# A change to a kernel

A Trainium2 kernel in raw Bass. Each change is traced through the code before it is run; then its result is given, and at the end why.

## The inputs

From the reference program:

~~~python
D_MODEL = 1024
BATCH = 1
SEQ = 256
DEPTH = 2
GRID_W = 64
CTX_LEN = 256
CHUNK = 128
ROWS_PER_CHUNK = CHUNK // GRID_W
A_GROUPS = 4
A_DIM = 128
A_WIDTH = A_GROUPS * A_DIM
B_HEADS = 4
B_DIM = 128
B_WIDTH = B_HEADS * B_DIM
MIX_WIDTH = A_WIDTH + B_WIDTH
REC_HEADS = 8
REC_DK = 128
REC_DV = 128
REC_WIDTH = REC_HEADS * REC_DV
SCAN_CHUNK = 64
D_FF = 2816
N_EXPERTS = 8
TOP_K = 2
D_EXPERT = 3584
EPS = 1e-6
F_FLOOR = 1e-30
kernel_name = 'hybrid_fourier_gmlp_hgrn2_moe_dit'
_drawn_inputs = setup_inputs
def setup_inputs(seed: int = 0) -> dict:
    key = jax.random.key(seed)
    ks = jax.random.split(key, 24)
    n_even = (DEPTH + 1) // 2
    n_odd = DEPTH // 2
    def nrm(k, shape, scale):
        return jax.random.normal(k, shape, jnp.float32) * scale
    def gain(k, shape, noise=0.02):
        return 1.0 + nrm(k, shape, noise)
    return {
        'x': nrm(ks[0], (BATCH, SEQ, D_MODEL), 1.0),
        'c': nrm(ks[1], (BATCH, D_MODEL), 1.0),
        'ctx': nrm(ks[2], (BATCH, CTX_LEN, D_MODEL), 1.0),
        'c_ctx': nrm(ks[3], (D_MODEL,), 1.0),
        'w_ada': nrm(ks[4], (DEPTH, D_MODEL, 6 * D_MODEL), 0.5 * D_MODEL ** -0.5),
        'b_ada': nrm(ks[5], (DEPTH, 6 * D_MODEL), 0.02),
        'norm_mix': gain(ks[6], (DEPTH, D_MODEL)),
        'norm_ffn': gain(ks[7], (DEPTH, D_MODEL)),
        'norm_out': gain(ks[8], (D_MODEL,)),
        'w_in_even': nrm(ks[9], (n_even, D_MODEL, A_WIDTH + 2 * B_WIDTH), D_MODEL ** -0.5),
        'gmlp_w': nrm(ks[10], (n_even, B_HEADS, CHUNK, CHUNK), 0.5 * CHUNK ** -0.5),
        'gmlp_b': gain(ks[11], (n_even, B_HEADS, CHUNK)),
        'w_out_even': nrm(ks[12], (n_even, MIX_WIDTH, D_MODEL), MIX_WIDTH ** -0.5),
        'w_in_odd': nrm(ks[13], (n_odd, D_MODEL, 5 * REC_WIDTH), D_MODEL ** -0.5),
        'rec_lb': gain(ks[14], (n_odd, 2, REC_WIDTH), 0.1),
        'rec_norm': gain(ks[15], (n_odd, REC_WIDTH)),
        'w_out_odd': nrm(ks[16], (n_odd, REC_WIDTH, D_MODEL), REC_WIDTH ** -0.5),
        'ffn_w1': nrm(ks[17], (n_even, D_MODEL, D_FF), D_MODEL ** -0.5),
        'ffn_w3': nrm(ks[18], (n_even, D_MODEL, D_FF), D_MODEL ** -0.5),
        'ffn_w2': nrm(ks[19], (n_even, D_FF, D_MODEL), D_FF ** -0.5),
        'router_w': nrm(ks[20], (n_odd, D_MODEL, N_EXPERTS), D_MODEL ** -0.5),
        'moe_w1': nrm(ks[21], (n_odd, N_EXPERTS, D_MODEL, D_EXPERT), D_MODEL ** -0.5),
        'moe_w3': nrm(ks[22], (n_odd, N_EXPERTS, D_MODEL, D_EXPERT), D_MODEL ** -0.5),
        'moe_w2': nrm(ks[23], (n_odd, N_EXPERTS, D_EXPERT, D_MODEL), D_EXPERT ** -0.5),
    }
def setup_inputs(seed=0):
    import zlib
    import numpy as np
    out = dict(_drawn_inputs(seed))
    spreads = {}
    factors = {'ctx': 8.0,
     'c_ctx': 8.0,
     'norm_mix': 6.547,
     'norm_ffn': 10.754,
     'norm_out': 9.193,
     'gmlp_b': 6.526,
     'rec_norm': 25.106}
    for name, (base, spread) in spreads.items():
        noise = np.random.default_rng([zlib.crc32(name.encode()), seed]).standard_normal(out[name].shape)
        drawn = base * np.exp(spread * noise) if base else spread * noise
        out[name] = jnp.asarray(drawn.astype(out[name].dtype))
    for name, factor in factors.items():
        out[name] = (out[name] * factor).astype(out[name].dtype)
    return out
~~~

## The kernel

This version passes the check below. Parts that the changes do not touch are left out, as marked.

~~~python
from contextlib import ExitStack
import numpy as np
import concourse.bass as bass
from concourse import mybir
F32 = mybir.dt.float32
F32R = mybir.dt.float32r
U8 = mybir.dt.uint8
U32 = mybir.dt.uint32
I32 = mybir.dt.int32
ALU = mybir.AluOpType
ACT = mybir.ActivationFunctionType
AX = mybir.AxisListType
P = 128
D = 1024
KT = D // P
N_LAT = 256
N_CTX = 256
NT = N_LAT + N_CTX
# ... lines 19 to 23 left out
HG = 2
NG = HEADS // HG
G_UNITS = 10
# ... lines 27 to 34 left out
BANK = 512
UNIT = 1024
R = 6
LEAD = 5
FF_COLS = 256
FF_IT = D_FF // FF_COLS
# ... lines 41 to 43 left out
UP_UNITS = CB * 8
EXP_UNITS = UP_UNITS + EXP_KT
U_IN_EVEN = 0
U_OUT_EVEN = U_IN_EVEN + 12
U_FFN = U_OUT_EVEN + 8
U_IN_ODD = U_FFN + FF_IT * 6
U_OUT_ODD = U_IN_ODD + 40
U_MOE = U_OUT_ODD + 8
C_ID, C_ONE, C_IOTA, C_TRI, C_SEL = 0, 128, 256, 384, 512
# ... lines 53 to 64 left out
V_C, V_CC, V_NMIX, V_NFFN, V_NOUT, V_LB, V_RNORM, V_ROWS = 0, 8, 16, 32, 48, 56, 72, 80
SH_M, SC_M, G_M, SH_F, SC_F, G_F = range(6)
# ... lines 67 to 69 left out
MASK_F = 4096
VEC_ROWS, B_ROWS = 12544, 12672
STATS = 13056
# ... lines 73 to 78 stand in the diff
G_LAT = HG * N_LAT
R_KF, R_T, R_KB, R_LF, R_LB, R_V, R_Q, R_G = (G_LAT * k for k in (0, 2, 4, 6, 8, 10, 12, 13))
R_SET = 14 * G_LAT
X_ACC, X_HID, X_SIL, X_Y, X_OUT = 0, 2048, 2560, 3072, 4096
SLOTS = 128
HALF = SLOTS // 2
X_G, X_SPR, X_YS, X_HS, X_SS = 4096, 4608, 5120, 5632, 5888
M_RING = 14
# ... lines 87 to 94 left out
FIXED = len(KINDS)
# ... lines 96 to 102 left out
W_KEY, W_SORT, W_ORD, W_CNT, W_CAP, W_SEL, W_PRE, W_PICK, W_OVER, W_TMP, W_LEFT, W_COMB = (
# ... lines 104 to 124 left out
UNITS = unit_order()
# ... lines 126 to 134 left out
def constants():
# ... lines 136 to 146 left out
    scale = 1.0 / np.sqrt(N_LAT * P)
# ... lines 148 to 159 left out
def build(nc, x, c, ctx_in, c_ctx, w_ada, b_ada, norm_mix, norm_ffn, norm_out, w_in_even, gmlp_wt, gmlp_b,
# ... lines 161 to 163 left out
    with es:
        def sb(name, shape, dt=F32):
            return es.enter_context(nc.sbuf_tensor(name, shape, dt))
        def sem(name):
            return es.enter_context(nc.semaphore(name))
# ... lines 169 to 171 left out
        xT = sb("xT", [P, KT, NT])
        h_hi = sb("h_hi", [P, KT * NT], F32R)
        h_lo = sb("h_lo", [P, KT * NT], F32R)
        s_hi = sb("s_hi", [P, 3072], F32R)
        s_lo = sb("s_lo", [P, 3072], F32R)
# ... lines 177 to 179 left out
        vT = sb("vT", [P, V_ROWS])
        bT = sb("bT", [P, 96])
        cond = sb("cond", [P, KT, 32])
        adaT = sb("adaT", [P, 2, 48, 2])
        coef = sb("coef", [P, KT, 2])
        lb = sb("lb", [P, 16])
# ... lines 186 to 191 stand in the diff
        rt_lo = sb("rt_lo", [P, KT * N_EXP], F32R)
        route = sb("route", [P, LT, 64])
        idx = sb("idx", [P, LT, 8], U32)
        rank = sb("rank", [P, LT, NO_COL + 1])
        comb = sb("comb", [P, LT, NO_COL + 1])
        trips = sb("trips", [P, T_EXPERT + NO_COL], I32)
# ... lines 198 to 207 left out
        ps = es.enter_context(nc.psum_tensor("ps", [P, 8, BANK], F32))
        ident = con[:, C_ID:C_ID + P]
        ones = con[:, C_ONE:C_ONE + P]
        iota = con[:, C_IOTA:C_IOTA + P]
        tri = con[:, C_TRI:C_TRI + P]
        def ar(at, n):
            return arena[:, at:at + n]
# ... lines 215 to 218 left out
        def hh(kt, a=0, b=NT):
            return h_hi[:, kt * NT + a:kt * NT + b]
        def hl(kt, a=0, b=NT):
            return h_lo[:, kt * NT + a:kt * NT + b]
# ... lines 223 to 227 left out
        hi_done, lo_done, pe_used = sem("hi_done"), sem("lo_done"), sem("pe_used")
# ... lines 229 to 231 left out
        cond_zero, cond_rdy, dve_seq = sem("cond_zero"), sem("cond_rdy"), sem("dve_seq")
        lb_dif, lb_exp = sem("lb_dif"), sem("lb_exp")
        ada_in = [sem(f"ada_in{k}") for k in range(A_SLOTS)]
# ... lines 235 to 240 stand in the diff
        dft_mm, dft_out, y_mm = sem("dft_mm"), sem("dft_out"), sem("y_mm")
        y32_done, yhi_done, ylo_done = sem("y32_done"), sem("yhi_done"), sem("ylo_done")
        resid = sem("resid")
        up_silu, hid_done = sem("up_silu"), sem("hid_done")
        hidhi, hidlo = sem("hidhi"), sem("hidlo")
# ... lines 246 to 317 left out
        def _(sp):
# ... lines 319 to 405 left out
            def moe_free(n):
# ... lines 407 to 411 left out
                else:
                    tau, part, v = UNITS[n - M_RING]
# ... lines 414 to 444 left out
        def _(pe):
            def three(dst, s_h, s_l, m_h, m_l, start, stop, **kw):
                pe.matmul(dst, s_h, m_h, start=start, stop=False, **kw)
                pe.matmul(dst, s_l, m_h, start=False, stop=False, **kw)
                return pe.matmul(dst, s_h, m_l, start=False, stop=stop, **kw)
            def unit(u, plus=0):
                pe.wait_ge(lo_done, plus + (u + 1))
                return w_hi[:, slot(u), :], w_lo[:, slot(u), :]
            def ada_unit(a, bank, start, stop):
                pe.wait_ge(ada_in[a % A_SLOTS], 16 * (a // A_SLOTS + 1))
                w = ada_slot(a)
                for j in range(4):
                    m = pe.matmul(ps[32 * j:32 * j + 32, bank, :], cond[:, a % KT, :], w[:, j * BANK:(j + 1) * BANK],
                                  start=start, stop=stop, skip_group_check=True)
                m.then_inc(ada_used, 1)
            def ada_pick(t, bank):
                pe.wait_ge(ada_row, t + 1)
                for q in range(4):
# ... lines 463 to 475 stand in the diff
            pe.transpose(ps[:, 0, 128:224], ar(B_ROWS, P)[0:96, :], con[0:96, C_ID:C_ID + 96]).then_inc(vec_tr, 1)
            pe.wait_ge(x_in, 16 * TT)
# ... lines 478 to 493 left out
            for blk, bank in ((0, 0), (1, 4)):
                for k in range(4):
                    hi, lo = unit(u)
# ... lines 497 to 514 left out
            for k in range(4):
                hi, lo = unit(u)
# ... lines 517 to 563 left out
            for h in range(B_H):
                for t in range(TT):
                    m = pe.matmul(ps[:, 4 + h, t * P:(t + 1) * P], ar(M_V + t * BANK + h * P, P),
                                  ar(M_GW + h * P, P), start=(t == 0), stop=False, skip_group_check=True)
                    m = pe.matmul(ps[:, 4 + h, t * P:(t + 1) * P], con[32:33, C_ONE:C_ONE + P],
                                  gb_row[:, h * P:(h + 1) * P], start=False, stop=(t == TT - 1),
# ... lines 570 to 600 stand in the diff
                    bank = 4 * (it % 2)
                    if it == 0:
                        pe.wait_ge(ada_done, 3)
                    if half == 1 and it < first + 2:
                        pe.wait_ge(resid, (12, 16)[it % 2])
                    elif it >= 2:
                        pe.wait_ge(hid_done, it - 1)
                    spare = 4 * ((it + 1) % 2)
                    for w in range(2):
                        if w == 1 and it in (2, 4, 8):
                            pe.wait_ge(ada_half, {2: 3, 4: 4, 8: 5}[it])
                        if w == 1 and it in (3, 5, 9):
                            pe.wait_ge(ada_row, {3: 4, 5: 5, 9: 6}[it])
                        if w == 1 and it in (4, 10):
                            pe.wait_ge(ada_done, {4: 4, 10: 6}[it])
                        for k in range(2):
                            hi, lo = unit(u)
                            for kk in range(4):
                                kt = 4 * k + kk
                                if it == 0 and w == 0:
                                    pe.wait_ge(h_done, KT + kt + 1)
# ... lines 622 to 625 left out
                            m.then_inc(pe_used, 1)
                            u += 1
                            if u - 1 - U_FFN in A_FFN:
# ... lines 629 to 631 left out
                                ada_unit(a, spare + 3, first_unit, w == 1 and k == 1)
                            if it in (3, 5, 9) and w == 1 and k == 0:
                                pe.wait_ge(hid_done, it)
                                ada_pick({3: 3, 5: 4, 9: 5}[it], spare + 2)
                last = first + count - 1
# ... lines 637 to 643 stand in the diff
                    for n in order:
                        if f == 0 and n == order[4]:
                            pe.wait_ge(hid_done, last + 1)
                        m = three(ps[:, n, :], hi[:, n * P:(n + 1) * P], lo[:, n * P:(n + 1) * P],
# ... lines 648 to 654 stand in the diff
                    if part == 0 and g > 0:
                        pe.wait_ge(v_rdy, g)
                    if part == 1 and g > 0:
                        pe.wait_ge(g_rdy, g)
                    if part == 2:
# ... lines 660 to 662 left out
                hi, lo = unit(U_IN_ODD + G_UNITS * g + k)
                for kk in range(4):
                    kt = 4 * half + kk
                    if g == 0 and part == 0:
                        pe.wait_ge(h_done, 2 * KT + kt + 1)
# ... lines 668 to 674 left out
                    for n in range(HG):
# ... lines 676 to 679 left out
                        else:
                            m = three(ps[:, part - 1, n * 256:(n + 1) * 256], hi[:, a:b], lo[:, a:b],
                                      hh(kt, 0, N_LAT), hl(kt, 0, N_LAT), kt == 0 and n == 0,
                                      kt == KT - 1 and n == HG - 1, skip_group_check=True)
                m.then_inc(pe_used, 1)
            def out_odd(k, blk):
                hi, lo = unit(U_OUT_ODD + 2 * k + blk)
# ... lines 687 to 700 stand in the diff
                if n == 0:
                    pe.wait_ge(b_rdy, g + 1)
                    if g > 0:
# ... lines 704 to 710 left out
                for seg in range(2):
                    for h in range(HG):
                        at = h * N_LAT + seg * P
                        dst = ps[:, 6 - n % 2, (seg * HG + h) * P:(seg * HG + h + 1) * P]
# ... lines 715 to 731 left out
            def outputs(g):
# ... lines 733 to 739 left out
                for h in range(HG):
                    dst = ps[:, 7, h * 256:(h + 1) * 256]
# ... lines 742 to 756 left out
            def diagonal(g):
# ... lines 758 to 762 left out
                for seg in range(2):
                    for h in range(HG):
                        dst = ps[:, 5, (seg * HG + h) * P:(seg * HG + h + 1) * P]
# ... lines 766 to 779 left out
            for g in range(-1, NG + 1):
                rec, end = 0 <= g < NG, g > 0
                for k in range(G_UNITS):
# ... lines 783 to 790 left out
                    if k == 3 and end:
                        pe.wait_ge(o_sq, g)
                        pe.matmul(ps[:, 7, :], ones, o_part(g - 1, 1), start=True, stop=True).then_inc(o_sum, 1)
# ... lines 794 to 801 left out
                    elif g < NG - 1:
                        project(g + 1, k)
                    elif g == NG - 1 and OUT_SLOT <= k < OUT_SLOT + 6:
# ... lines 805 to 811 stand in the diff
                for t in range(LT):
                    m = three(ps[:, 2 * t, 0:N_EXP], hh(kt, t * P, (t + 1) * P), hl(kt, t * P, (t + 1) * P),
                              rt_hi[:, kt * N_EXP:(kt + 1) * N_EXP], rt_lo[:, kt * N_EXP:(kt + 1) * N_EXP],
# ... lines 815 to 870 left out
            def scatter(kind, n, half, adds, last_s=None):
# ... lines 872 to 880 left out
                if kind == "s" and n == s_index(Q_TURN):
                    for k in range(4):
                        dst = ps[:, 6 + k // 2, k % 2 * 256:k % 2 * 256 + 256]
# ... lines 884 to 891 left out
                for k in range(4):
                    dst = ps[:, 6 + k // 2, k % 2 * 256:k % 2 * 256 + 256]
# ... lines 894 to 908 left out
            def spread_strips(q):
                for t in range(LT):
                    hot = onehot_s[:, t, q * QUART:(q + 1) * QUART].bitcast(F32)
                    for j in range(4):
                        pe.matmul(ps[j * QUART:(j + 1) * QUART, 7, t * P:(t + 1) * P], hot, ident, start=True, stop=True,
                                  skip_group_check=True)
# ... lines 915 to 920 left out
            def moe_turn(kind, tau, m, s, prev, adds, nxt):
# ... lines 922 to 929 left out
                def old_outputs(v):
                    if v in places:
                        x = places.index(v)
                        what, half = steps[x]
# ... lines 934 to 1033 left out
                for cb in range(CB):
                    if has_m:
                        pe.wait_ge(et_lo, m * CB + cb + 1)
                        for kt in range(4 * cb, 4 * cb + 4):
                            hi, lo = m_unit(UP_UNITS + kt)
# ... lines 1039 to 1084 left out
            last = adds_before(FIXED - 1) // 2
# ... lines 1086 to 1104 left out
        def _(act):
            split = [0]
            def hi(o):
# ... lines 1108 to 1110 left out
                else:
                    act.wait_ge(*moe_seen(M_ORDER[o - U_MOE]))
                    src = moe_slot(M_ORDER[o - U_MOE])
                if o >= R:
                    act.wait_ge(pe_used, o - R + 1)
                act.activation(w_hi[:, o % R, :], src, ACT.Copy).then_inc(hi_done, 1)
            def split_to(n):
                while split[0] < n:
                    hi(split[0])
                    split[0] += 1
            def ada_top(t, bank):
# ... lines 1122 to 1135 stand in the diff
                               ACT.Sqrt).then_inc(std_done, 1)
            def norm_hi(n, width):
                for kt in range(KT):
                    act.wait_ge(h32_done, KT * n + kt + 1)
                    act.activation(hh(kt, 0, width), ar(NORM_AT[n] + (3 + kt % 4) * NT, width),
                                   ACT.Copy).then_inc(hhi_done, 1)
                    if n == 0 and kt in (4, 6):
                        split_to(split[0] + 1)
            act.wait_ge(vec_out, 1)
            act.wait_ge(cond_zero, 1)
            for s in range(2):
                m = act.activation(cond[:, :, s], vT[:, V_C + s * KT:V_C + (s + 1) * KT], ACT.Silu)
            m.then_inc(cond_rdy, 1)
            act.wait_ge(lb_dif, 1)
            act.activation(lb[:, :], lb[:, :], ACT.Exp).then_inc(lb_exp, 1)
            for kt in range(KT):
# ... lines 1152 to 1158 stand in the diff
            act.activation(ar(ADA_ROW, BANK), ps[:, 1, :], ACT.Copy).then_inc(ada_row, 1)
            norm_hi(0, NT)
            split_to(U_IN_EVEN + 4 + LEAD)
            ada_top(1, 7)
            split_to(U_IN_EVEN + 8 + LEAD)
            act.wait_ge(pe_used, U_IN_EVEN + 8)
# ... lines 1165 to 1167 left out
            act.wait_ge(pe_used, U_IN_EVEN + 12)
            act.wait_ge(mask_rdy, 1)
            for n in range(4):
                act.activation(ar(M_V + n * BANK, BANK), ps[:, n, :], ACT.Gelu).then_inc(v_out, 1)
# ... lines 1172 to 1180 left out
            for g in range(4):
                act.wait_ge(y_mm, g + 1)
                act.activation(hh(g), ps[:, g, :], ACT.Copy).then_inc(yhi_done, 1)
# ... lines 1184 to 1193 stand in the diff
                act.activation(s_hi[:, f % 6 * NT:(f % 6 + 1) * NT], ar(F_HID + f * NT, NT), ACT.Copy).then_inc(hidhi, 1)
            u = U_FFN
            for first, count in FF_HALF:
                for it in range(first, first + count):
                    if it == first + count - 1:
                        act.wait_ge(hid_done, first + 2)
# ... lines 1200 to 1203 left out
                    act.wait_ge(pe_used, u)
# ... lines 1205 to 1208 left out
                    if it in (1, 3, 7):
                        ada_top({1: 3, 3: 4, 7: 5}[it], 4 * ((it + 1) % 2) + 3)
                act.wait_ge(hid_done, first + count)
# ... lines 1212 to 1223 stand in the diff
                    act.wait_ge(o_mm, p - 1)
                act.activation(by_head(base(p) + (R_LF, R_LB)[d]),
                               ps[:, 2 * d:2 * d + 2, :].rearrange("p h (s t) -> p h s t", s=2),
                               ACT.Copy).then_inc(z_out, 1)
            def gate_soft(p):
                for d in range(2):
                    act.wait_ge(z_abs, 2 * p + d + 1)
                    act.activation(gate_temp(p, d), gate_temp(p, d), ACT.Exp).then_inc(z_exp, 1)
                for d in range(2):
                    act.wait_ge(z_exp, 2 * p + d + 1)
                    act.activation(gate_temp(p, d), gate_temp(p, d), ACT.Ln, bias=1.0).then_inc(soft_rdy, 1)
# ... lines 1235 to 1259 left out
            for g in range(-1, NG + 1):
                p, rec, end, proj = g + 1, 0 <= g < NG, g > 0, g < NG - 1
                for k in range(G_UNITS):
# ... lines 1263 to 1294 left out
                    if k == 6 and proj:
                        act.wait_ge(pe_used, U_IN_ODD + G_UNITS * p + 6)
                        act.activation(ar(base(p) + R_V, TT * HG * P), ps[:, 0:2, :], ACT.Copy).then_inc(v_rdy, 1)
                        gate_soft(p)
                        if p == 0:
                            act.activation(lnlb[:, :], lb1[:, :], ACT.Ln).then_inc(lnlb_in, 1)
                    if k == 8 and proj:
                        act.wait_ge(lnlb_rdy, 1)
# ... lines 1303 to 1314 stand in the diff
            for part in (s_hi, s_lo):
                for t in range(LT):
                    for kq in range(2):
                        act.wait_ge(tk_mm, n + 1)
                        act.activation(part[:, t * D + kq * BANK:t * D + (kq + 1) * BANK], ps[:, 4 + n % 4, :],
                                       ACT.Copy).then_inc(tk_out, 1)
                        n += 1
            def gather_hi(m):
                act.wait_ge(ga_mm, tally(m, 1, 1))
                act.activation(s_hi[:, 2048:3072], ps[:, 0:2, :], ACT.Copy).then_inc(ga_hi, 1)
            def gathered_s(s, bank):
                act.wait_ge(sx_ga, tally(s, 1, 1))
                act.activation(ar(X_G, KT * HALF), ps[:, bank, :], ACT.Copy).then_inc(sx_g, 1)
# ... lines 1328 to 1334 left out
            def turned_s(s, cb, bank, quart):
                act.wait_ge(sx_mm, tally(s, CB, cb + 1))
                dst = hidden_s[:, cb * 4 * HALF:(cb + 1) * 4 * HALF]
                if quart:
                    dst = dst.rearrange("p (j q c) -> p q j c", j=4, q=2)
                    out_of = ps[:, bank, 0:256].rearrange("p (q j c) -> p q j c", q=2, j=4)
                else:
                    dst = dst.rearrange("p (j q c) -> p q j c", j=2, q=2)
                    out_of = ps[:, bank, 0:256].rearrange("p (q j c) -> p q j c", q=2, j=2)
                act.activation(dst, out_of, ACT.Copy).then_inc(sx_t, 1)
            def moe_turn(kind, tau, m, s, prev, nxt):
                has_m, has_s, both, quart = kind != "S", kind != "M", kind in ("Q", "P"), kind == "Q"
                prev_kind, prev_m, prev_s = prev
                for v in range(EXP_UNITS):
# ... lines 1349 to 1352 left out
                    if v % 8 == 0 and 8 <= v <= UP_UNITS:
                        cb = v // 8 - 1
                        if has_m:
                            act.wait_ge(pe_used, U_MOE + m * EXP_UNITS + v)
                            bank = cb % 2 if both else 2 * (cb % 2)
# ... lines 1358 to 1404 left out
        def _(dve):
# ... lines 1406 to 1411 left out
            def lo(o):
# ... lines 1413 to 1416 left out
            def split_to(n):
                while split[0] < n:
                    lo(split[0])
                    split[0] += 1
            def ada_sum(t, bank):
                dve.wait_ge(ada_used, KT * (t + 1))
                dve.wait_ge(ada_half, t)
                dve.tensor_tensor(ar(ADA_ROW, BANK), ar(ADA_ROW, BANK), ps[:, bank, :], ALU.add).then_inc(ada_row, 1)
            def ada_cols(t, bank):
                layer, third = t // 3, t % 3
                dve.wait_ge(ada_sel, t + 1)
                dst = adaT[:, layer, 16 * third:16 * (third + 1), :].rearrange("p (j q) s -> p j q s", j=4)
                add = bias[:, layer, 16 * third:16 * (third + 1), :].rearrange("p (j q) s -> p j q s", j=4)
                src = ps[:, bank, 0:32].rearrange("p (q j s) -> p j q s", q=4, j=4)
                for s in range(2):
                    m = dve.tensor_tensor(dst[:, :, :, s], src[:, :, :, s], add[:, :, :, s], ALU.add)
                m.then_inc(ada_done, 1)
            def norm_var(n, width):
                inv = ar(NORM_AT[n] + 2 * NT, width)
                dve.wait_ge(sq_mm, KT * (n + 1))
                dve.tensor_scalar(inv, ps[:, 3, 0:width], 1.0 / D, EPS, ALU.mult, ALU.add).then_inc(var_done, 1)
                dve.wait_ge(std_done, n + 1)
                link(dve.reciprocal(inv, inv))
            def norm_dve(n, width, layer, gain, sh, sc, streams):
                base = NORM_AT[n]
                inv = ar(base + 2 * NT, width)
                for s in range(2):
                    m = dve.scalar_tensor_tensor(coef[:, :, s], adaT[:, layer, sc * KT:(sc + 1) * KT, s], 1.0,
                                                 vT[:, gain + layer * KT:gain + (layer + 1) * KT], ALU.add, ALU.mult)
                link(m)
                def lo_h(kt):
                    dve.wait_ge(hhi_done, KT * n + kt + 1)
                    dve.tensor_tensor(hl(kt, 0, width), ar(base + (3 + kt % 4) * NT, width),
                                      hh(kt, 0, width).bitcast(F32), ALU.subtract).then_inc(h_done, 1)
                for kt in range(KT):
                    if kt >= 2:
                        lo_h(kt - 2)
                    if kt >= 4:
                        dve.wait_ge(h_done, KT * n + kt - 3)
                    t = ar(base + (3 + kt % 4) * NT, width)
                    link(dve.tensor_tensor(t, xT[:, kt, 0:width], inv, ALU.mult))
                    for s in range(streams):
                        a, b = s * N_LAT, (s + 1) * N_LAT
                        m = dve.tensor_scalar(t[:, a:b], t[:, a:b], coef[:, kt, s:s + 1],
                                              adaT[:, layer, sh * KT + kt, s:s + 1], ALU.mult, ALU.add)
                    m.then_inc(h32_done, 1)
                    if n == 0 and kt in (6, 7):
# ... lines 1464 to 1469 stand in the diff
                    m = dve.scalar_tensor_tensor(xT[:, kt, a:b], src[:, a:b],
                                                 adaT[:, layer, gate * KT + kt, s:s + 1], xT[:, kt, a:b],
                                                 ALU.mult, ALU.add)
                m.then_inc(resid, 1)
            dve.wait_ge(con_in, 16)
            dve.memset(eps[:, :], EPS)
# ... lines 1476 to 1480 left out
            bias = bT[:, :].rearrange("p (l v) -> p l v", l=2).unsqueeze(3).broadcast_to([P, 2, 48, 2])
            lbv = vT[:, V_LB:V_LB + 16]
            dve.tensor_tensor(lb[:, :], lbv, lbv, ALU.subtract).then_inc(lb_dif, 1)
# ... lines 1484 to 1511 left out
            dve.tensor_scalar(rs[:, :], mv[:, :, 1], EPS, None, ALU.add).then_inc(lnv, 1)
            dve.wait_ge(lns, 1)
            link(dve.reciprocal(rs[:, :], rs[:, :]))
            for k in range(16):
                vt = ar(M_V + k * P, P)
                dve.tensor_scalar(vt, vt, mv[:, k, 0:1], rs[:, k:k + 1], ALU.subtract, ALU.mult).then_inc(ln_done, 1)
            for g in range(4):
                dve.wait_ge(yhi_done, g + 1)
                dve.tensor_tensor(hl(g), ps[:, g, :], hh(g).bitcast(F32), ALU.subtract).then_inc(ylo_done, 1)
            for h in range(4):
                dve.wait_ge(y_mm, 4 + h + 1)
                if h >= 2:
                    dve.wait_ge(ylo_done, 4 + h - 1)
                dve.tensor_tensor(ar(M_TMP + h % 2 * NT, NT), ps[:, 4 + h, :], ar(M_U + h * NT, NT),
                                  ALU.mult).then_inc(y32_done, 1)
# ... lines 1527 to 1546 stand in the diff
                dve.tensor_tensor(s_lo[:, sl], ar(F_HID + f * NT, NT), s_hi[:, sl].bitcast(F32),
                                  ALU.subtract).then_inc(hidlo, 1)
            u = U_FFN
            for half, (first, count) in enumerate(FF_HALF):
                for it in range(first, first + count):
# ... lines 1552 to 1563 left out
                                      ALU.mult).then_inc(hid_done, 1)
                    if it in (2, 4, 8):
                        ada_sum({2: 3, 4: 4, 8: 5}[it], 4 * ((it + 1) % 2) + 3)
# ... lines 1567 to 1581 stand in the diff
                    dve.wait_ge(rlo_done, (p - 1) * HG)
                z = ar(base(p) + (R_LF, R_LB)[d], 2 * G_LAT)
                dve.scalar_tensor_tensor(gate_temp(p, d), z, -1.0, z, ALU.mult, ALU.min).then_inc(z_abs, 1)
            def gate_logs(p, d):
# ... lines 1586 to 1589 left out
                dve.scalar_tensor_tensor(kfl, lfl, 0.0, gate_temp(p, d), ALU.max, ALU.add).then_inc(soft_out, 1)
                dve.wait_ge(soft_out, 2 * p + d + 1)
                dve.scalar_tensor_tensor(lfl, lfl, 0.0, gate_temp(p, d), ALU.min, ALU.subtract).then_inc(s_log, 1)
# ... lines 1593 to 1651 left out
            for g in range(-1, NG + 1):
                p, rec, end, proj = g + 1, 0 <= g < NG, g > 0, g < NG - 1
                for k in range(G_UNITS):
# ... lines 1655 to 1673 left out
                    if k == 5 and end:
                        for h in range(HG):
                            n = (g - 1) * HG + h
                            dve.wait_ge(rhi_done, n + 1)
                            dve.tensor_tensor(s_lo[:, n * N_LAT:(n + 1) * N_LAT], lat(base(g - 1) + R_T)[:, h, :],
                                              s_hi[:, n * N_LAT:(n + 1) * N_LAT].bitcast(F32),
                                              ALU.subtract).then_inc(rlo_done, 1)
# ... lines 1681 to 1688 left out
                            dve.tensor_scalar(lnlb[:, :], lnlb[:, :], LN_NONE, None, ALU.max).then_inc(lnlb_rdy, 1)
                    if k == 9 and proj:
                        for d in range(2):
# ... lines 1692 to 1706 stand in the diff
            link(m)
            for t in range(LT):
                m = dve.max(route[:, t, 8:16], route[:, t, 0:8])
# ... lines 1710 to 1714 left out
            dve.tensor_tensor(route[:, :, 50:51], route[:, :, 9:10], route[:, :, 8:9], ALU.subtract).then_inc(rt_dif, 1)
# ... lines 1716 to 1721 left out
            dve.tensor_tensor(route[:, :, 32:40], route[:, :, 18:26], route[:, :, 40:48], ALU.add).then_inc(pick, 1)
# ... lines 1723 to 1745 left out
            def route_sort():
# ... lines 1747 to 1751 left out
                order = ar(W_ORD, LEVELS2)
# ... lines 1753 to 1818 left out
            def one_hots_s(col, first):
                for t in range(LT):
                    dst = onehot_s[:, t, :].rearrange("p (j c) -> p j c", j=2)
# ... lines 1822 to 1973 left out
def kernel(**inputs):
# ... lines 1975 to 1978 left out
    for name in _INS:
# ... lines 1980 to 1984 left out
        args.append(nc.dram_tensor(f"in_{name}", a.shape, mybir.dt.from_np(a.dtype), kind="ExternalInput").ap())
    for name, a in zip(("cst", "msk"), constants()):
        arrays[name] = a
        args.append(nc.dram_tensor(name, a.shape, mybir.dt.from_np(a.dtype), kind="ExternalInput").ap())
    args.append(nc.dram_tensor("out", (1, N_LAT, D), F32, kind="ExternalOutput").ap())
    build(nc, *args)
    return _run(nc, [arrays], core_ids=[0]).results[0]["out"]
~~~

## The check

Each version is built for the chip and then run in the instruction-level simulator with its race detector on. The run must end, and the outputs must be finite and agree with the reference within bounds. A version can fail by a data race, a semaphore race, a deadlock, NaN or inf, wrong values, a read of memory that it has not written, or a refusal by the build. The simulator fills memory that was never written with NaN and refuses most reads of bytes that still belong to an earlier tile.

## Change 1, to the kernel above

~~~diff
--- before.py
+++ after.py
@@ -73,6 +73,9 @@
 GB_ROW = 13312
 ADA_ROW = 13824
 A_SLOT_AT = [(4096, 9728), (6144, 8192), (6144, 8192), (8192, 10240), (8192, 10240), (8192, 10240)]
+NORM_ORDER = [range(KT), (0, 1, 2, 3, 5, 6, 7, 4), (4, 5, 6, 7, 0, 1, 2, 3), range(KT)]
+NORM_BANK = [3, 3, 4, 4]
+NORM_XC = [None, 0, 0, 4096]
 RESID_AT = [0, 0, 16, 24, 32]
 NORM_AT = [6144, 8192, 8192, 8192, 8192]
 F_HID, F_SIL = 0, 6144
@@ -186,6 +189,7 @@
         lb1 = sb("lb1", [P, 16])
         lnlb = sb("lnlb", [P, 16])
         eps = sb("eps", [P, 1])
+        junk = sb("junk", [P, 1])
         scratch = sb("scratch", [P, A_COLS])
         rt32 = sb("rt32", [P, KT * N_EXP])
         rt_hi = sb("rt_hi", [P, KT * N_EXP], F32R)
@@ -235,6 +239,7 @@
         ada_used, ada_half = sem("ada_used"), sem("ada_half")
         ada_row, ada_sel, ada_done = sem("ada_row"), sem("ada_sel"), sem("ada_done")
         sq_done, sq_mm, var_done, std_done = sem("sq_done"), sem("sq_mm"), sem("var_done"), sem("std_done")
+        coef_rdy, bank_done = sem("coef_rdy"), sem("bank_done")
         h32_done, hhi_done, h_done = sem("h32_done"), sem("hhi_done"), sem("h_done")
         a_out, u_out, v_out = sem("a_out"), sem("u_out"), sem("v_out")
         lnv, lns, ln_done = sem("lnv"), sem("lns"), sem("ln_done")
@@ -463,13 +468,11 @@
                     m = pe.matmul(ps[:, bank, 8 * q:8 * q + 8], ar(ADA_ROW + q * P, P), con[:, C_SEL:C_SEL + 8],
                                   start=True, stop=True)
                 m.then_inc(ada_sel, 1)
-            def norm_sum(n, width):
-                if 0 < n < 4:
-                    pe.wait_ge(resid, RESID_AT[n] + (4 if n < 3 else KT))
-                for kt in range(KT):
-                    pe.wait_ge(sq_done, KT * n + kt + 1)
-                    pe.matmul(ps[:, 3, 0:width], ones, ar(NORM_AT[n] + kt % 2 * NT, width),
-                              start=(kt == 0), stop=(kt == KT - 1)).then_inc(sq_mm, 1)
+            def norm_sum(n, width, first=0, last=KT):
+                for i in range(first, last):
+                    pe.wait_ge(sq_done, KT * n + i + 1)
+                    pe.matmul(ps[:, NORM_BANK[n], 0:width], ones, ar(NORM_AT[n] + i % 2 * NT, width),
+                              start=(i == 0), stop=(i == KT - 1)).then_inc(sq_mm, 1)
             pe.wait_ge(con_in, 16)
             pe.wait_ge(vec_in, 16 * 8)
             pe.transpose(ps[:, 0, 0:V_ROWS], ar(VEC_ROWS, P)[0:V_ROWS, :], con[0:V_ROWS, C_ID:C_ID + V_ROWS])
@@ -570,31 +573,48 @@
                                   skip_group_check=True)
                 m.then_inc(y_mm, 1)
             u = U_OUT_EVEN
-            for blk in range(2):
-                bank = 4 * blk
-                for k in range(4):
-                    hi, lo = unit(u)
+            def out_even(n, kk, k, blk, hi, lo):
+                a, b, kt = kk * BANK + n * P, kk * BANK + (n + 1) * P, 2 * k + kk
+                return three(ps[:, 4 * blk + n, :], hi[:, a:b], lo[:, a:b], hh(kt), hl(kt), kt == 0, kt == KT - 1)
+            for k in range(4):
+                hi, lo = unit(u)
+                for kk in range(2):
+                    pe.wait_ge(ylo_done, 2 * k + kk + 1 if k >= 2 else 4)
+                    for n in range(4):
+                        m = out_even(n, kk, k, 0, hi, lo)
+                m.then_inc(pe_used, 1)
+                u += 1
+                if k == 0:
+                    pe.wait_ge(y32_done, 1)
+                ada_unit(2 * KT + 4 + k, 4, k == 0, k == 3)
+            pe.wait_ge(ylo_done, 8)
+            for k in range(2):
+                hi, lo = unit(u)
+                for kk in range(2):
+                    for n in (1, 2, 3, 0):
+                        if k == 0 and kk == 0 and n == 0:
+                            pe.wait_ge(ada_row, 3)
+                        m = out_even(n, kk, k, 1, hi, lo)
+                m.then_inc(pe_used, 1)
+                u += 1
+                if k == 1:
+                    pe.wait_ge(resid, 1)
+                    ada_pick(2, 0)
+            ends = [unit(u), unit(u + 1)]
+            for n in (1, 2, 3, 0):
+                for k in (2, 3):
                     for kk in range(2):
-                        kt = 2 * k + kk
-                        if blk == 0:
-                            pe.wait_ge(ylo_done, kt + 1 if kt >= 4 else 4)
-                        else:
-                            pe.wait_ge(ylo_done, 8)
-                        for n in ((0, 1, 2, 3), (1, 2, 3, 0))[blk]:
-                            if blk == 1 and kt == 0 and n == 0:
-                                pe.wait_ge(ada_row, 3)
-                            a, b = kk * BANK + n * P, kk * BANK + (n + 1) * P
-                            m = three(ps[:, bank + n, :], hi[:, a:b], lo[:, a:b], hh(kt), hl(kt), kt == 0, kt == KT - 1)
-                    m.then_inc(pe_used, 1)
-                    u += 1
-                    if blk == 0:
-                        if k == 0:
-                            pe.wait_ge(y32_done, 1)
-                        ada_unit(2 * KT + 4 + k, 4, k == 0, k == 3)
-                    elif k == 1:
-                        pe.wait_ge(resid, 1)
-                        ada_pick(2, 0)
-            norm_sum(1, NT)
+                        m = out_even(n, kk, k, 1, *ends[k - 2])
+                    if n == 0:
+                        m.then_inc(pe_used, 1)
+                if n != 0:
+                    m.then_inc(bank_done, 1)
+                if n == 1:
+                    pe.wait_ge(resid, 4)
+                    norm_sum(1, NT, 0, 4)
+                if n == 3:
+                    norm_sum(1, NT, 4, 5)
+            norm_sum(1, NT, 5)
             u = U_FFN
             for half, (first, count) in enumerate(FF_HALF):
                 for it in range(first, first + count):
@@ -637,7 +657,8 @@
                 order = [(n + 4 * ((last + 1) % 2)) % KT for n in range(KT)]
                 pe.wait_ge(hid_done, last)
                 pe.wait_ge(ada_done, (5, 6)[half])
-                for f in range(2 * count):
+                by_bank = 3 if half == 1 else 0
+                for f in range(2 * count - by_bank):
                     pe.wait_ge(hidlo, 2 * first + f + 1)
                     hi, lo = unit(u)
                     sl = f % 6 * NT
@@ -648,7 +669,22 @@
                                   s_hi[:, sl:sl + NT], s_lo[:, sl:sl + NT], f == 0, f == 2 * count - 1)
                     m.then_inc(pe_used, 1)
                     u += 1
-            norm_sum(2, NT)
+            ends = []
+            for f in range(2 * count - by_bank, 2 * count):
+                pe.wait_ge(hidlo, 2 * first + f + 1)
+                ends.append((f, f % 6 * NT) + unit(u))
+                u += 1
+            for i, n in enumerate(order):
+                for f, sl, hi, lo in ends:
+                    m = three(ps[:, n, :], hi[:, n * P:(n + 1) * P], lo[:, n * P:(n + 1) * P],
+                              s_hi[:, sl:sl + NT], s_lo[:, sl:sl + NT], False, f == 2 * count - 1)
+                    if i == KT - 1:
+                        m.then_inc(pe_used, 1)
+                if i < KT - 1:
+                    m.then_inc(bank_done, 1)
+                if i >= 2:
+                    norm_sum(2, NT, i - 2, i - 1)
+            norm_sum(2, NT, KT - 2)
             def project(g, k):
                 part, half = k // 2, k % 2
                 if half == 0:
@@ -687,14 +723,23 @@
                 pe.wait_ge(rlo_done, 2 * k + 2)
                 if k == 0 and blk == 0:
                     pe.wait_ge(g_rdy, NG)
+                def part(kk, n):
+                    kt, a, b = 2 * k + kk, kk * BANK + n * P, kk * BANK + (n + 1) * P
+                    dst = ps[:, 2 * blk + n // 2, n % 2 * 256:n % 2 * 256 + 256]
+                    return three(dst, hi[:, a:b], lo[:, a:b], s_hi[:, kt * N_LAT:(kt + 1) * N_LAT],
+                                 s_lo[:, kt * N_LAT:(kt + 1) * N_LAT], kt == 0 and n % 2 == 0,
+                                 kt == KT - 1 and n % 2 == 1, skip_group_check=True)
+                if k == 3:
+                    for n in range(4):
+                        for kk in range(2):
+                            m = part(kk, n)
+                        m.then_inc(bank_done if n < 3 else pe_used, 1)
+                        if 4 * blk + n >= 2:
+                            norm_sum(3, N_LAT, 4 * blk + n - 2, 4 * blk + n - 1)
+                    return
                 for kk in range(2):
-                    kt = 2 * k + kk
                     for n in range(4):
-                        a, b = kk * BANK + n * P, kk * BANK + (n + 1) * P
-                        dst = ps[:, 2 * blk + n // 2, n % 2 * 256:n % 2 * 256 + 256]
-                        m = three(dst, hi[:, a:b], lo[:, a:b], s_hi[:, kt * N_LAT:(kt + 1) * N_LAT],
-                                  s_lo[:, kt * N_LAT:(kt + 1) * N_LAT], kt == 0 and n % 2 == 0,
-                                  kt == KT - 1 and n % 2 == 1, skip_group_check=True)
+                        m = part(kk, n)
                 m.then_inc(pe_used, 1)
             def level(g, n):
                 b, hs = base(g), LEVELS[n]
@@ -805,7 +850,7 @@
                         out_odd((k - OUT_SLOT) // 2, k % 2)
             out_odd(3, 0)
             out_odd(3, 1)
-            norm_sum(3, N_LAT)
+            norm_sum(3, N_LAT, KT - 2)
             pe.wait_ge(rt_rdy, 1)
             for kt in range(KT):
                 pe.wait_ge(h_done, 3 * KT + kt + 1)
@@ -1122,14 +1167,30 @@
                 act.wait_ge(ada_used, KT * t + 4)
                 act.wait_ge(ada_sel, t)
                 act.activation(ar(ADA_ROW, BANK), ps[:, bank, :], ACT.Copy).then_inc(ada_half, 1)
-            def squares(n, width):
+            def square(n, i, width):
+                if i >= 2:
+                    act.wait_ge(sq_mm, KT * n + i - 1)
+                act.activation(ar(NORM_AT[n] + i % 2 * NT, width), xT[:, NORM_ORDER[n][i], 0:width],
+                               ACT.Square).then_inc(sq_done, 1)
+            def norm(n, width, layer, sh, streams):
+                act.wait_ge(coef_rdy, n)
+                for i, kt in enumerate(NORM_ORDER[n]):
+                    act.wait_ge(resid, RESID_AT[n] + i + 1)
+                    square(n, i, width)
+                    for s in range(streams):
+                        act.activation(ar(NORM_XC[n] + kt * width + s * N_LAT, N_LAT), xT[:, kt, s * N_LAT:(s + 1) * N_LAT],
+                                       ACT.Identity, scale=coef[:, kt, s:s + 1])
+                inv = ar(NORM_AT[n] + 2 * NT, width)
+                act.wait_ge(sq_mm, KT * (n + 1))
+                act.activation(inv, ps[:, NORM_BANK[n], 0:width], ACT.Ln, bias=eps[:, 0:1], scale=1.0 / D).then_inc(var_done, 1)
+                act.wait_ge(var_done, n + 1)
+                act.activation(inv, inv, ACT.Exp, scale=-0.5).then_inc(std_done, 1)
                 for kt in range(KT):
-                    if n > 0:
-                        act.wait_ge(resid, RESID_AT[n] + kt + 1)
-                    if n > 0 or kt >= 2:
-                        act.wait_ge(sq_mm, KT * n + kt - 1)
-                    act.activation(ar(NORM_AT[n] + kt % 2 * NT, width), xT[:, kt, 0:width],
-                                   ACT.Square).then_inc(sq_done, 1)
+                    act.wait_ge(h32_done, KT * n + kt + 1)
+                    for s in range(streams):
+                        m = act.activation(hh(kt, s * N_LAT, (s + 1) * N_LAT), ar(NORM_XC[n] + kt * width + s * N_LAT, N_LAT),
+                                           ACT.Identity, bias=adaT[:, layer, sh * KT + kt, s:s + 1])
+                    m.then_inc(hhi_done, 1)
             def norm_std(n, width):
                 act.wait_ge(var_done, n + 1)
                 act.activation(ar(NORM_AT[n] + 2 * NT, width), ar(NORM_AT[n] + 2 * NT, width),
@@ -1152,7 +1213,8 @@
                 act.wait_ge(x_tr, kt + 1)
                 act.activation(xT[:, kt, :], ps[:, (1 + kt) % 8, :], ACT.Copy).then_inc(x_out, 1)
             act.wait_ge(x_out, 8)
-            squares(0, NT)
+            for i in range(KT):
+                square(0, i, NT)
             norm_std(0, NT)
             split_to(2)
             act.wait_ge(ada_used, KT)
@@ -1184,10 +1246,10 @@
             for h in range(4):
                 act.wait_ge(y32_done, h + 1)
                 act.activation(hh(4 + h), ar(M_TMP + h % 2 * NT, NT), ACT.Copy).then_inc(yhi_done, 1)
-            split_to(U_OUT_EVEN + 8 + LEAD)
-            squares(1, NT)
-            norm_std(1, NT)
-            norm_hi(1, NT)
+            split_to(U_FFN + LEAD - 1)
+            act.activation(junk[:, :], eps[:, :], ACT.Ln)
+            norm(1, NT, 0, SH_F, 2)
+            split_to(U_FFN + LEAD)
             def hidden_hi(f, slot_free=0):
                 if slot_free:
                     act.wait_ge(pe_used, slot_free)
@@ -1212,12 +1274,11 @@
                 for f in range(2 * count):
                     if f >= 4:
                         hidden_hi(f, u + f - 6 + 1 if f >= 6 else 0)
-                    split_to(u + f + LEAD)
+                    split_to(min(u + f + LEAD, U_IN_ODD + LEAD - 2))
                 u += 2 * count
+            act.activation(junk[:, :], eps[:, :], ACT.Ln)
+            norm(2, NT, 1, SH_M, 2)
             split_to(U_IN_ODD + LEAD)
-            squares(2, NT)
-            norm_std(2, NT)
-            norm_hi(2, NT)
             def gate_out(p, d):
                 act.wait_ge(pe_used, U_IN_ODD + G_UNITS * p + 2 * d + 2)
                 if p >= 2:
@@ -1303,12 +1364,10 @@
                         for d in range(2):
                             gate_exp(p, d)
                     split_to(units_before(g, k) + 1 + LEAD)
-            split_to(U_OUT_ODD + 8 + LEAD)
-            squares(3, N_LAT)
-            norm_std(3, N_LAT)
-            norm_hi(3, N_LAT)
             act.wait_ge(rt_in, 16)
             act.activation(rt_hi[:, :], rt32[:, :], ACT.Copy).then_inc(rt_hid, 1)
+            split_to(U_OUT_ODD + 8 + LEAD)
+            norm(3, N_LAT, 1, SH_F, 1)
             act.wait_ge(rt_dif, 1)
             act.activation(route[:, :, 50:51], route[:, :, 50:51], ACT.Exp).then_inc(rt_exp, 1)
             n = 0
@@ -1464,6 +1523,28 @@
                         split_to(split[0] + 1)
                 lo_h(KT - 2)
                 lo_h(KT - 1)
+            def norm_coef(layer, gain, sc):
+                for s in range(2):
+                    m = dve.scalar_tensor_tensor(coef[:, :, s], adaT[:, layer, sc * KT:(sc + 1) * KT, s], 1.0,
+                                                 vT[:, gain + layer * KT:gain + (layer + 1) * KT], ALU.add, ALU.mult)
+                m.then_inc(coef_rdy, 1)
+            def norm(n, width, layer, sh, streams):
+                inv = ar(NORM_AT[n] + 2 * NT, width)
+                def low(kt):
+                    dve.wait_ge(hhi_done, KT * n + kt + 1)
+                    for s in range(streams):
+                        a, b = s * N_LAT, (s + 1) * N_LAT
+                        m = dve.scalar_tensor_tensor(hl(kt, a, b), ar(NORM_XC[n] + kt * width + a, N_LAT),
+                                                     adaT[:, layer, sh * KT + kt, s:s + 1], hh(kt, a, b).bitcast(F32),
+                                                     ALU.add, ALU.subtract)
+                    m.then_inc(h_done, 1)
+                dve.wait_ge(std_done, n + 1)
+                for kt in range(KT):
+                    xc = ar(NORM_XC[n] + kt * width, width)
+                    dve.tensor_tensor(xc, xc, inv, ALU.mult).then_inc(h32_done, 1)
+                    if kt:
+                        low(kt - 1)
+                low(KT - 1)
             def add_resid(kt, src, layer, gate, streams):
                 for s in range(streams):
                     a, b = s * N_LAT, (s + 1) * N_LAT
@@ -1527,20 +1608,22 @@
                 dve.wait_ge(yhi_done, 4 + h + 1)
                 dve.tensor_tensor(hl(4 + h), ar(M_TMP + h % 2 * NT, NT), hh(4 + h).bitcast(F32),
                                   ALU.subtract).then_inc(ylo_done, 1)
-            for blk in range(2):
-                split_to(U_OUT_EVEN + 4 * blk + 4 + LEAD)
-                dve.wait_ge(pe_used, U_OUT_EVEN + 4 * (blk + 1))
-                if blk == 0:
-                    ada_sum(2, 4)
-                    dve.wait_ge(ada_done, 2)
-                for n in range(4):
-                    add_resid(4 * blk + n, ps[:, 4 * blk + n, :], 0, G_M, 2)
-                if blk == 0:
-                    split_to(U_OUT_EVEN + 6 + LEAD)
-                    ada_cols(2, 0)
-            norm_var(1, NT)
+            split_to(U_OUT_EVEN + 4 + LEAD)
+            dve.wait_ge(pe_used, U_OUT_EVEN + 4)
+            ada_sum(2, 4)
+            dve.wait_ge(ada_done, 2)
+            for n in range(4):
+                add_resid(n, ps[:, n, :], 0, G_M, 2)
+            split_to(U_OUT_EVEN + 6 + LEAD)
+            ada_cols(2, 0)
             dve.wait_ge(ada_done, 3)
-            norm_dve(1, NT, 0, V_NFFN, SH_F, SC_F, 2)
+            norm_coef(0, V_NFFN, SC_F)
+            split_to(U_FFN + LEAD - 1)
+            for i, n in enumerate((1, 2, 3, 0)):
+                dve.wait_ge(*((bank_done, i + 1) if i < 3 else (pe_used, U_FFN)))
+                add_resid(4 + n, ps[:, 4 + n, :], 0, G_M, 2)
+            norm(1, NT, 0, SH_F, 2)
+            split_to(U_FFN + LEAD)
             def hidden_lo(f, tile):
                 dve.wait_ge(hidhi, tile + 1)
                 sl = slice(f % 6 * NT, (f % 6 + 1) * NT)
@@ -1567,15 +1650,20 @@
                 for f in range(2 * count):
                     if f >= 4:
                         hidden_lo(f, 2 * first + f)
-                    split_to(u + f + LEAD)
+                    split_to(min(u + f + LEAD, U_IN_ODD + LEAD - 2))
                 u += 2 * count
-                split_to(u + LEAD)
-                dve.wait_ge(pe_used, u)
-                for n in range(KT):
-                    add_resid(n, ps[:, n, :], 0, G_F, 2)
-            norm_var(2, NT)
+                if half == 0:
+                    split_to(u + LEAD)
+                    dve.wait_ge(pe_used, u)
+                    for n in range(KT):
+                        add_resid(n, ps[:, n, :], 0, G_F, 2)
             dve.wait_ge(ada_done, 6)
-            norm_dve(2, NT, 1, V_NMIX, SH_M, SC_M, 2)
+            norm_coef(1, V_NMIX, SC_M)
+            for i, n in enumerate(NORM_ORDER[2]):
+                dve.wait_ge(*((bank_done, 3 + i + 1) if i < KT - 1 else (pe_used, U_IN_ODD)))
+                add_resid(n, ps[:, n, :], 0, G_F, 2)
+            norm(2, NT, 1, SH_M, 2)
+            split_to(U_IN_ODD + LEAD)
             def gate_abs(p, d):
                 dve.wait_ge(z_out, 2 * p + d + 1)
                 if d == 0 and p >= 2:
@@ -1692,15 +1780,14 @@
                             gate_floor(p, d)
                             context(p, d)
                     split_to(units_before(g, k) + 1 + LEAD)
-            split_to(U_OUT_ODD + 8 + LEAD)
-            for blk in range(2):
-                dve.wait_ge(pe_used, U_OUT_ODD + 7 + blk)
-                for n in range(4):
-                    add_resid(4 * blk + n, ps[:, 2 * blk + n // 2, n % 2 * 256:n % 2 * 256 + 256], 1, G_M, 1)
-            norm_var(3, N_LAT)
-            norm_dve(3, N_LAT, 1, V_NFFN, SH_F, SC_F, 1)
             dve.wait_ge(rt_hid, 1)
             dve.tensor_tensor(rt_lo[:, :], rt32[:, :], rt_hi[:, :].bitcast(F32), ALU.subtract).then_inc(rt_rdy, 1)
+            split_to(U_OUT_ODD + 8 + LEAD)
+            norm_coef(1, V_NFFN, SC_F)
+            for n in range(KT):
+                dve.wait_ge(*((bank_done, 10 + n // 4 * 3 + n % 4 + 1) if n % 4 < 3 else (pe_used, U_OUT_ODD + 7 + n // 4)))
+                add_resid(n, ps[:, n // 2, n % 2 * 256:n % 2 * 256 + 256], 1, G_M, 1)
+            norm(3, N_LAT, 1, SH_F, 1)
             dve.wait_ge(lg_mm, 1)
             for t in range(LT):
                 m = dve.tensor_copy(route[:, t, 0:8], ps[:, 2 * t, 0:N_EXP])
~~~

### Trace

1. Hunks in order.
- Constants NORM_ORDER, NORM_BANK and NORM_XC; buffer `junk`; semaphores `coef_rdy` and `bank_done`.
- PE `norm_sum`: takes slices `first`/`last`, writes bank 3 (n=0,1) or bank 4 (n=2,3), and loses its resid wait.
- PE out_even: block 1 finishes its banks one by one, with norm_sum(1) between them.
- PE FFN down: the last three f of half 1 go bank by bank, with norm_sum(2) between.
- PE `out_odd`: k==3 goes tile by tile, with `bank_done` and norm_sum(3) between.
- ACT: `square` and `norm` replace `squares`, norm_std and norm_hi for n≥1; split_to limits change; the router copy moves earlier.
- DVE: `norm_coef` and `norm` replace norm_var and norm_dve for n≥1; resid adds wait on `bank_done`; the router low part moves earlier.

2. Weight ring around norm 1. Can `ends = [unit(u), unit(u + 1)]` starve? It needs lo_done U_OUT_EVEN+8. `split_to(U_FFN + LEAD - 1)` ends with o=U_FFN+3, and `act.wait_ge(pe_used, o - R + 1)` asks U_FFN-2 = U_OUT_EVEN+6. PE reaches that after k=1 of block 1, before `ends`. DVE first splits to U_OUT_EVEN+6+LEAD, so its last o is U_FFN+2; if `lo` (printed only in part) waits like `hi`, it needs pe_used U_OUT_EVEN+5. It then does ada_cols(2,0), fed by `ada_pick(2, 0)` after `pe.wait_ge(resid, 1)`. No cycle appears.

3. Norm 1 order. PE does n=1, raises bank_done 1, waits resid 4, then runs norm_sum(1,NT,0,4). That needs sq_done 9..12. ACT needs coef_rdy 1, which DVE gives after ada_done 3, itself after resid 4 and ada_cols. Square i=2 waits sq_mm 9, from PE's first sum. So it moves. After n=3, i=4 is kt=5, needing resid 5, from bank_done 1. The final i=7 is kt=4, waiting pe_used U_FFN, raised twice at n=0 (k=2,3). The order (5,6,7,4) agrees with `NORM_ORDER[1]`.

4. PSUM in norm 1. Sums go to bank 3; its former reader was add_resid(3), closed by `pe.wait_ge(resid, 4)`. Block 1 uses banks 4 to 7, one whole bank per n (`ps[:, 4 * blk + n, :]`), so a DVE read of bank 5 after bank_done 1 meets PE writes only in other banks. No shared bank.

5. Norm data. xc = x·coef on ACT, times inv on DVE, plus shift: the same formula. inv = exp(-0.5·ln(sum/D+EPS)); the Ln to Exp read on ACT is fenced by `act.wait_ge(var_done, n + 1)`. var_done is 1 from DVE in n=0, then 2 to 4 from ACT, each wait following its own increment. DVE reads xc after std_done, which comes later on the FIFO ACT queue; the second read in `low` comes after hhi_done, itself after h32_done. `coef` is overwritten only after the previous norm's std_done was seen by DVE. `junk` is written and never read. `eps` is set by the DVE memset near its start; the first Ln follows many DVE semaphores. Scale and bias operands are [P,1] columns, legal on ACT.

6. Arena for n=1,2. XC takes columns 0..4095, squares and inv 8192..9727. For n=2, F_HID tiles are read by hidden_hi on ACT and hidden_lo on DVE before the adds that raise resid, so writing XC after resid 17 is ordered. The next writer, gate_out(0), waits pe_used U_IN_ODD+2, which needs h_done 24. The SP waits that refill ADA slots and the MoE ring are left out; nothing is concluded from them.

7. FFN half 1. first=6 and count=5 follow if the halves are 6 and 5 (FF_HALF is left out, though `it` values and resid 12/16 fit). last=10 gives order 4,5,6,7,0,1,2,3, equal to NORM_ORDER[2]. bank_done runs 4..10 and the eighth is pe_used U_IN_ODD. Units in `ends`: U_IN_ODD-3..-1. The cap U_IN_ODD+LEAD-2 makes last o = U_IN_ODD+2, needing pe_used U_IN_ODD-3, reached before `ends`. norm_sum(2) first writes bank 4 after sq_done 17, which implies resid 17 and so bank 4 already read. Here too each n has a whole bank.

8. out_odd(3, blk). Is the grouping still one bank per tile? `dst = ps[:, 2 * blk + n // 2, n % 2 * 256:n % 2 * 256 + 256]`: n=0 and n=1 both lie in bank 0 for blk 0, n=2 and 3 in bank 1; for blk 1, banks 2 and 3. The new loop does n=0 with kk=0,1, then `m.then_inc(bank_done if n < 3 else pe_used, 1)`, value 11. The norm_sum test `4 * blk + n >= 2` is false for n=0, so PE goes straight on to n=1: six matmuls into ps[:,0,256:512].

9. The DVE side: n=0 waits `bank_done`, 10+0+0+1 = 11, then add_resid(0, `ps[:, n // 2, n % 2 * 256:...]`) reads ps[:,0,0:256]. Does PE wait on anything before writing n=1? `part` has no wait, and units and rlo_done were waited for above. So DVE reads bank 0, all quadrants, while PE writes bank 0, all quadrants. The columns are disjoint, but the Trainium skill's PSUM page says two engines on one bank and quadrant collide even at disjoint columns, and that guarding must go by bank and quadrant.

10. Could something hide it? DVE reaches that wait early: norm_coef and the router low part precede it and need nothing from out_odd(3). Even a late DVE would not be ordered against n=1. In the removed code, DVE waited for pe_used U_OUT_ODD+7, after all four tiles of the block, so both halves of both banks were finished. The collision repeats: n=2 raises 13, then norm_sum(3,0,1) runs on bank 4. That sum waits sq_done 25, hence resid 25 only, which does not cover DVE's read of n=2, and PE then writes n=3 into bank 1. Blk 1, n=4 (value 14) against n=5 in bank 2, and n=6 against n=7 in bank 3, have the same shape.

11. Remaining places. bank_done ends at 16 with matching thresholds; pe_used is raised once per out_odd call. Norm 3's XC 4096..6143 and squares at 8192 come after resid 25, after rlo_done 8. The position of SP's rt_in load is not printed.

12. Weighing. Steps 2 to 7 close on printed waits. Steps 8 to 10 leave an unordered PE write and DVE read of one PSUM bank in out_odd(3, 0), on every schedule, and nothing earlier is seen to fail. The columns differ, so values might come out right in a lenient model, but the check counts a bank conflict as a race. The forecast is a data race on PSUM bank 0, between add_resid(0) and the matmuls of tile 1.

Verdict before the run: it fails with a data race (chance of passing: 10 in 100).

### Result

The version was refused by the build.

~~~text
IndexError: list index out of range
  line 2077, in kernel: build(nc, *args)
  line 449, in build: @block.tensor
  line 1136, in _: norm_sum(4, N_LAT)
  line 474, in norm_sum: pe.matmul(ps[:, NORM_BANK[n], 0:width], ones, ar(NORM_AT[n] + i % 2 * NT, width),
~~~

## Trying a fix

The call `norm_sum(4, N_LAT)` indexes `NORM_BANK`, to which the change gave entries 0 to 3 only; before it every sum went to bank 3. The fifth entry must be 3, the bank which that sum had before, as no hunk changes its reader. The change also removed `squares`. Only there do printed lines use `RESID_AT[4]`, so a left-out `squares(4, ...)` in the ACT block, built later, is likely; the helper returns for it. Apart from the message, the bank sharing of steps 8 to 10 remains: tiles 2j and 2j+1 of `out_odd` share a bank, so here DVE is to wait for the odd one. Thresholds 12 and 15 are `bank_done` after tiles 1 and 5; tiles 2, 3, 6 and 7 wait on `pe_used`. Changing the waits keeps every increment and PE's interleaving.

~~~diff
--- before.py
+++ after.py
@@ -75,5 +75,5 @@
 A_SLOT_AT = [(4096, 9728), (6144, 8192), (6144, 8192), (8192, 10240), (8192, 10240), (8192, 10240)]
 NORM_ORDER = [range(KT), (0, 1, 2, 3, 5, 6, 7, 4), (4, 5, 6, 7, 0, 1, 2, 3), range(KT)]
-NORM_BANK = [3, 3, 4, 4]
+NORM_BANK = [3, 3, 4, 4, 3]
 NORM_XC = [None, 0, 0, 4096]
 RESID_AT = [0, 0, 16, 24, 32]
@@ -1192,4 +1192,12 @@
                                            ACT.Identity, bias=adaT[:, layer, sh * KT + kt, s:s + 1])
                     m.then_inc(hhi_done, 1)
+            def squares(n, width):
+                for kt in range(KT):
+                    if n > 0:
+                        act.wait_ge(resid, RESID_AT[n] + kt + 1)
+                    if n > 0 or kt >= 2:
+                        act.wait_ge(sq_mm, KT * n + kt - 1)
+                    act.activation(ar(NORM_AT[n] + kt % 2 * NT, width), xT[:, kt, 0:width],
+                                   ACT.Square).then_inc(sq_done, 1)
             def norm_std(n, width):
                 act.wait_ge(var_done, n + 1)
@@ -1786,5 +1794,5 @@
             norm_coef(1, V_NFFN, SC_F)
             for n in range(KT):
-                dve.wait_ge(*((bank_done, 10 + n // 4 * 3 + n % 4 + 1) if n % 4 < 3 else (pe_used, U_OUT_ODD + 7 + n // 4)))
+                dve.wait_ge(*((bank_done, 12 + n // 4 * 3) if n % 4 < 2 else (pe_used, U_OUT_ODD + 7 + n // 4)))
                 add_resid(n, ps[:, n // 2, n % 2 * 256:n % 2 * 256 + 256], 1, G_M, 1)
             norm(3, N_LAT, 1, SH_F, 1)
~~~

The fifth sum has a bank again, the one its reader uses, and a left-out `squares` call would resolve. The later DVE waits make no cycle: PE raises `bank_done` 12 before it needs square 25, `pe_used` U_OUT_ODD+7 before square 27, and `bank_done` 15 before square 29. The build stopped early, so nothing of the reordered norms has run. Left-out users of the arena, bank 4 and the ada slots are the main risk. Chance of passing: 62 in 100.

The patched version deadlocked.

~~~text
DeadlockException: Deadlock detected!
simulate(): machine quiescent with 38 timeline(s) still parked — deadlock:
  core 0 I-16096: parked on SemWait { wait: SyncWait { sync_type: semaphore, id: 116, ant_name: Some("pe_used"), wait_mode: sem_ge_imm, wait_value: Some(133), wait_reg: None }, receive_overhead_ns: 8 }
  core 0 I-16098: parked on DeviceAcquire { device: Engine { engine: Activation, component: WAIT_STAGE }, role: OTHER, parts: DeviceParts { mask: 65535, mode: 0 } }
  core 0 I-18394: parked on SemWait { wait: SyncWait { sync_type: semaphore, id: 114, ant_name: Some("hi_done"), wait_mode: sem_ge_imm, wait_value: Some(139), wait_reg: None }, receive_overhead_ns: 7 }
  core 0 I-18395: parked on DeviceAcquire { device: Engine { engine: DVE, component: WAIT_STAGE }, role: OTHER, parts: DeviceParts { mask: 65535, mode: 0 } }
[cut]
~~~

### A second try, on top of the first

The build error is gone and a deadlock it hid now shows. U_OUT_ODD is 126, so `split_to(U_OUT_ODD + 8 + LEAD)` ends with o = 138. Its `hi` waits for `pe_used` 138 - 6 + 1 = 133, the parked value, and DVE is parked on `hi_done` 139 for the same unit. PE raises 133 at the end of `out_odd(3, 0)`. The change put `norm_sum(3, N_LAT, 0, 1)` before that end: it needs `sq_done` 25, which ACT gives only after the split, and DVE's adds stand behind its own split. The message is cut before any PE line. A repair must let both engines enter norm 3 with `pe_used` 132. Stopping at LEAD - 1, as norm 1 does, makes o = 137 last; unit 138 follows each engine's norm. Norms 1 and 2 already stop early.

~~~diff
--- before.py
+++ after.py
@@ -1375,6 +1375,7 @@
             act.wait_ge(rt_in, 16)
             act.activation(rt_hi[:, :], rt32[:, :], ACT.Copy).then_inc(rt_hid, 1)
+            split_to(U_OUT_ODD + 8 + LEAD - 1)
+            norm(3, N_LAT, 1, SH_F, 1)
             split_to(U_OUT_ODD + 8 + LEAD)
-            norm(3, N_LAT, 1, SH_F, 1)
             act.wait_ge(rt_dif, 1)
             act.activation(route[:, :, 50:51], route[:, :, 50:51], ACT.Exp).then_inc(rt_exp, 1)
@@ -1791,5 +1792,5 @@
             dve.wait_ge(rt_hid, 1)
             dve.tensor_tensor(rt_lo[:, :], rt32[:, :], rt_hi[:, :].bitcast(F32), ALU.subtract).then_inc(rt_rdy, 1)
-            split_to(U_OUT_ODD + 8 + LEAD)
+            split_to(U_OUT_ODD + 8 + LEAD - 1)
             norm_coef(1, V_NFFN, SC_F)
             for n in range(KT):
@@ -1797,4 +1798,5 @@
                 add_resid(n, ps[:, n // 2, n % 2 * 256:n % 2 * 256 + 256], 1, G_M, 1)
             norm(3, N_LAT, 1, SH_F, 1)
+            split_to(U_OUT_ODD + 8 + LEAD)
             dve.wait_ge(lg_mm, 1)
             for t in range(LT):
~~~

Unit 137 needs `pe_used` 132, which PE raises before `out_odd(3, 0)`, and PE's last two units, 132 and 133, are split by then. Unit 138 comes after both norms, when 133 has been raised, and still precedes the MoE turns, so the running count is as before. The simulator got through norms 1 and 2. What remains is the arena under norm 3's 4096 to 6143, the left-out final norm, and the values. Chance of passing: 77 in 100.

The patched version passed the check.

The run confirms that the build completes and that this schedule ends with no race, deadlock or wrong value; the patched version was not run on a chip. The patch cures the fault. It gives up the overlap of a bank's even tile add with the odd tile's matmuls. No run tested those waits alone. The restored `squares` was a guess at left-out lines; none shows it is called. The second try's "must" holds only while PE's first norm 3 sums stay inside `out_odd(3, 0)`; moving them behind its `pe_used` increment would also break the cycle.

## Why change 1 failed

The rule comes from the code and the message: a list must have an entry for every index that a call passes. `NORM_BANK` replaced a literal bank in `norm_sum`, and Python looks the entry up while the tensor block is being traced. In the passing kernel the literal 3 served every n, and the one list that `norm_sum` indexed for every n, `NORM_AT`, has five entries.

The second fault has its own rule, which follows from the waits: an engine must not stand, before work that PE needs, at a weight unit whose ring slot PE frees only after that work. Before the change all of PE's norm 3 sums came after both `out_odd(3, 0)` and `out_odd(3, 1)`, so ACT could fill the ring to its full lead first. The change moved the first sums inside these calls and left the limit of `split_to` before the norm as it was.

On a chip. The build refuses this version, so no program exists and nothing reaches a chip.

The trace in hindsight. Step 1 went wrong: it records "bank 3 (n=0,1) or bank 4 (n=2,3)" and no later step asks whether n stops at 3. The range of n was assumed from the rewritten calls. Printed code pointed to a fifth norm: `RESID_AT = [0, 0, 16, 24, 32]` and `NORM_AT` each have five entries, V_NOUT names an output norm, and the removed guard `if 0 < n < 4:` makes sense only if n can be 4. Step 12's "nothing earlier is seen to fail" is therefore false.

Step 10 is false where it says that DVE reaches its wait early. The two pieces of work it names need nothing from `out_odd(3)`, but it passes over `split_to(U_OUT_ODD + 8 + LEAD)`, which stands before `norm_coef` on DVE and before `norm(3, ...)` on ACT. Steps 2 and 7 checked the weight ring around norms 1 and 2, and no step checked it here. That split needs `pe_used` 133, which PE raises only after all four tiles of `out_odd(3, 0)`. So in the version as traced DVE's reads of banks 0 and 1 were ordered after those tiles. Step 9's "DVE reads bank 0, all quadrants, while PE writes bank 0", step 10's "Even a late DVE would not be ordered against n=1" and step 12's forecast of a race on bank 0 are false for that reason. The first try's run shows both engines stopped at that split, so once it builds the version deadlocks before any add of norm 3, and the race "on every schedule" of step 12 is not reached.

Steps 8 and 9 point to a further fault, which no run met: it was open for the tiles of `out_odd(3, 1)`, and mending the split opens it for those of `out_odd(3, 0)` too. Their reading of the grouping holds: `bank_done` was raised after one 256-column tile, and nothing on PE held back the next tile in the same bank until DVE had read that one. Mending only the list and the split would have left it open. The patched version does not have it, because DVE now waits for both tiles of a bank before it reads either.

To carry over. When a change turns a fixed bank into a lookup by norm number, count the new list against every index its callers can pass, using the lengths of the sibling tables and any removed guard on that index. When it moves a sum between two weight units, recount the ring limit at that place too.
